# A change to a kernel

A Trainium2 kernel in Tile for eight cores. Each change is traced through the code before it is run; then its result is given, and at the end why.

## The inputs

From the reference program:

~~~python
D_MODEL = 1024
BATCH = 1
SEQ = 1024
DEPTH = 2
N_MIXERS = 2
N_GLA = (DEPTH + 1) // 2
N_DIFF = DEPTH // 2
GLA_HEADS = 4
GLA_DK = D_MODEL // 2
GLA_DV = D_MODEL
GLA_HK = GLA_DK // GLA_HEADS
GLA_HV = GLA_DV // GLA_HEADS
GLA_GATE_RANK = 16
GLA_TAU = 16.0
GLA_CHUNK = 64
DIFF_HEADS = 8
DIFF_HEAD_DIM = D_MODEL // (2 * DIFF_HEADS)
Q_BLOCK = 128
D_FF = -(-8 * D_MODEL // (3 * 256)) * 256
NORM_EPS = 1e-6
SUBLN_EPS = 1e-5
kernel_name = "hybrid_gla_diffattn_swiglu"
_drawn_inputs = setup_float32
def setup_float32(seed: int = 0) -> dict:
    key = jax.random.key(0)
    ks = jax.random.split(key, 20)
    D = D_MODEL
    def w(k, shape, fan_in):
        return jax.random.normal(k, shape, jnp.float32) * fan_in ** -0.5
    def gain(k, shape):
        return 1.0 + 0.02 * jax.random.normal(k, shape, jnp.float32)
    gla_in_w = 2 * GLA_DK + 2 * GLA_DV
    return {
        "x": jax.random.normal(ks[0], (BATCH, SEQ, D), jnp.float32),
        "gla_w_in": w(ks[1], (N_GLA, D, gla_in_w), D),
        "gla_w_gate_a": w(ks[2], (N_GLA, D, GLA_GATE_RANK), D),
        "gla_w_gate_b": w(ks[3], (N_GLA, GLA_GATE_RANK, GLA_DK), GLA_GATE_RANK),
        "gla_b_gate": 0.1 * jax.random.normal(ks[4], (N_GLA, GLA_DK), jnp.float32),
        "gla_norm": gain(ks[5], (N_GLA, GLA_HV)),
        "gla_w_out": w(ks[6], (N_GLA, GLA_DV, D), GLA_DV),
        "diff_w_in": w(ks[7], (N_DIFF, D, 3 * D), D),
        "diff_lam_q1": 0.1 * jax.random.normal(ks[8], (N_DIFF, DIFF_HEAD_DIM), jnp.float32),
        "diff_lam_k1": 0.1 * jax.random.normal(ks[9], (N_DIFF, DIFF_HEAD_DIM), jnp.float32),
        "diff_lam_q2": 0.1 * jax.random.normal(ks[10], (N_DIFF, DIFF_HEAD_DIM), jnp.float32),
        "diff_lam_k2": 0.1 * jax.random.normal(ks[11], (N_DIFF, DIFF_HEAD_DIM), jnp.float32),
        "diff_norm": gain(ks[12], (N_DIFF, 2 * DIFF_HEAD_DIM)),
        "diff_w_out": w(ks[13], (N_DIFF, D, D), D),
        "norm_mixer": gain(ks[14], (DEPTH, D)),
        "norm_ffn": gain(ks[15], (DEPTH, D)),
        "ffn_w_in": w(ks[16], (DEPTH, D, 2 * D_FF), D),
        "ffn_w_out": w(ks[17], (DEPTH, D_FF, D), D_FF),
        "norm_final": gain(ks[18], (D,)),
    }
def setup_float32(seed=0):
    import zlib
    import numpy as np
    out = dict(_drawn_inputs(seed))
    spreads = {}
    factors = {'gla_norm': 3.797,
     'diff_lam_k1': 8.0,
     'diff_lam_q2': 8.0,
     'diff_norm': 6.419,
     'norm_ffn': 2.761,
     'norm_final': 2.902}
    for name, (base, spread) in spreads.items():
        noise = np.random.default_rng([zlib.crc32(name.encode()), seed]).standard_normal(out[name].shape)
        drawn = base * np.exp(spread * noise) if base else spread * noise
        out[name] = __import__('jax').numpy.asarray(drawn.astype(out[name].dtype))
    for name, factor in factors.items():
        out[name] = (out[name] * factor).astype(out[name].dtype)
    return out
def setup_inputs():
    return {k: jnp.asarray(v).astype(jnp.bfloat16) for k, v in setup_float32(0).items()}
~~~

## The kernel

This version passes the check below. Parts that the changes do not touch are left out, as marked.

~~~python
import math
import ml_dtypes
import numpy as np
from concourse import bass, mybir
from concourse.libnrt import ArmIdentity
from concourse.masks import make_identity
from concourse.replica_groups import get_dma_mask_from_physical
BF = mybir.dt.bfloat16
F32 = mybir.dt.float32
ACT = mybir.ActivationFunctionType
ALU = mybir.AluOpType
AX = mybir.AxisListType
GROUPS = [list(range(8))]
LAMBDA_INIT = 0.8 - 0.6 * math.exp(-0.3)
F0 = 256
F1 = 96
def input_shard_spec():
    return {"x": (None, ("core_a", "core_b", "hbm"), None)}
def kernel(tc, ins, outs):
    nc = tc.nc
    out = outs[0]
    pid = nc.sync.partition_id()
    from contextlib import ExitStack
    with ExitStack() as ctx:
        cpool = ctx.enter_context(tc.sbuf_pool(name="consts", bufs=1))
        wpool = ctx.enter_context(tc.sbuf_pool(name="weights", bufs=1))
        apool = ctx.enter_context(tc.sbuf_pool(name="acts", bufs=1))
        ptp = ctx.enter_context(tc.psum_pool(name="ptp", bufs=1))
# ... lines 29 to 33 left out
        def psum_layout(**bufs):
            pstack.close()
            for nme, n in bufs.items():
                mm[nme] = pstack.enter_context(tc.psum_pool(name=f"ps_{nme}", bufs=n, reuse_waits="tile"))
        def bank(dt=F32, shape=None):
            return mm["bank"].tile(shape or [128, 512], dt, name="bank", tag="bank")
        psum_layout(bank=7)
        wsrc = cpool.tile([128, 512], BF, name="wsrc")
        nc.vector.memset(wsrc[:], 0.5)
        def warm(n):
            ps = bank()
            for i in range(n):
                nc.tensor.matmul(ps[:], lhsT=wsrc[:, 0:128], rhs=wsrc[:], start=(i == 0), stop=(i == n - 1))
        warm(5)
        eye = np.eye(128, dtype=np.float32)
        tri_ki = np.triu(np.ones((128, 128), np.float32))
        neg_qk = np.where(np.tril(np.ones((128, 128))) > 0, 0.0, -1e30).astype(np.float32)
        cstb_np = np.concatenate([eye, neg_qk, neg_qk.T, tri_ki], axis=1).astype(ml_dtypes.bfloat16)
        cstb_d = nc.inline_tensor(np.ascontiguousarray(cstb_np))
        cst_d = nc.inline_tensor(np.ascontiguousarray(eye))
        halves = np.zeros((8, 128, 2), np.float32)
        halves[4:, :, 0] = 1.0
        halves[:4, :, 1] = 1.0
        flag_d = nc.inline_tensor(halves)
        cstb = cpool.tile([128, 512], BF, name="cstb")
        vrow = cpool.tile([16, 128], BF, name="vrow")
        nc.scalar.dma_start(out=vrow[:], in_=ins["norm_mixer"].rearrange("a (k p) -> (a k) p", p=128))
        cst = cpool.tile([128, 128], F32, name="cst")
        ident_f = cst[:, 0:128]
        eyeb = cpool.tile([128, 128], BF, name="eyeb")
        ident = eyeb[:]
        make_identity(nc, ident)
        negqk = cstb[:, 128:256]
        negkq = cstb[:, 256:384]
        tri = cstb[:, 384:512]
        def sync_load(out, in_, gate=None):
            ld = nc.sync.dma_start(out=out, in_=in_)
            if gate is not None:
                tc.add_manual_dep(
                    ld.ins,
                    gate.ins.name,
                    mybir.DependencyInfo(mybir.DependencyClass.Sync, mybir.DependencyReason.DATA),
                    reason="weights queue behind the exchange",
                )
            return ld
        xraw = cpool.tile([128, 1024], BF, name="xraw")
        nc.sync.dma_start(out=xraw[:, 0:256], in_=ins["x"][0][:, 0:256])
        nc.sync.dma_start(out=xraw[:, 256:1024], in_=ins["x"][0][:, 256:1024])
        NM = 16
        NV = 20
        vrow2 = cpool.tile([NV, 128], BF, name="vrow2")
        half = pid // 4
        head = pid % 4
        gw = ins["gla_w_in"][0].rearrange("(k p) c -> p k c", p=128)
        wga = wpool.tile([128, 8, 16], BF, name="wga")
        nc.scalar.dma_start(out=wga[:], in_=ins["gla_w_gate_a"][0].rearrange("(k p) c -> p k c", p=128))
        wk = wpool.tile([128, 8, 128], BF, name="wk")
        nc.sync.dma_start(out=wk[:], in_=gw[:, :, bass.ds(head * 128 + 512, 128)])
        flag = cpool.tile([128, 2], F32, name="flag")
        nc.sync.dma_start(out=flag[:], in_=flag_d[bass.ds(pid, 1)].rearrange("o p f -> (o p) f"))
        nc.sync.dma_start(out=vrow2[19:20, :], in_=ins["gla_b_gate"][:, bass.ds(head * 128, 128)])
        wb = wpool.tile([16, 128], BF, name="wb")
        nc.sync.dma_start(out=wb[:], in_=ins["gla_w_gate_b"][0][:, bass.ds(head * 128, 128)])
        nc.sync.dma_start(out=vrow2[0:16, :], in_=ins["norm_ffn"].rearrange("a (k p) -> (a k) p", p=128))
        nc.sync.dma_start(out=vrow2[16:17, :], in_=ins["diff_norm"][:, :])
        nc.sync.dma_start(out=vrow2[17:19, :], in_=ins["gla_norm"].rearrange("a (k p) -> (a k) p", p=128))
        wq = wpool.tile([128, 8, 128], BF, name="wq")
        wv = wpool.tile([128, 8, 256], BF, name="wv")
        wr = wpool.tile([128, 8, 256], BF, name="wr")
        wo_gla = wpool.tile([128, 8, 1024], BF, name="wo_gla", tag="womix")
        dw = ins["diff_w_in"][0].rearrange("(k p) c -> p k c", p=128)
        wdq = wpool.tile([128, 8, 128], BF, name="wdq")
        wdk = wpool.tile([128, 8, 128], BF, name="wdk")
        wdv = wpool.tile([128, 8, 128], BF, name="wdv")
        lam_in = cpool.tile([128, 4, 64], BF, name="lam_in")
        gfin = cpool.tile([128, 1024], BF, name="gfin")
        def load_ffn_in(layer, gate):
            w = ins["ffn_w_in"][layer].rearrange("(k p) c -> p k c", p=128)
            w0 = wpool.tile([128, 8, 2, F0], BF, name=f"fin0_{layer}", tag="fin0")
            w1 = wpool.tile([128, 8, 2, F1], BF, name=f"fin1_{layer}", tag="fin1")
            for u in range(2):
                sync_load(w0[:, :, u, :], w[:, :, bass.ds(pid * 352 + u * 2816, F0)], gate)
            for u in range(2):
                sync_load(w1[:, :, u, :], w[:, :, bass.ds(pid * 352 + u * 2816 + F0, F1)], gate)
            return w0, w1
        def load_ffn_out(layer, t, parts, gate):
            w = ins["ffn_w_out"][layer]
            for r in parts:
                if r < 8:
# ... lines 123 to 137 left out
        ones_f = cpool.tile([128, 128], F32, name="ones_f")
        nc.vector.memset(ones_f[:], 1.0)
        mhalf = cpool.tile([128, 8], F32, name="mhalf")
        nc.vector.memset(mhalf[:], -0.5)
        vcol = cpool.tile([128, NM + NV], F32, name="vcol")
        vps = bank(BF, shape=[128, NM])
        dnorm = cpool.tile([128, 1], F32, name="dnorm")
        nbg = cpool.tile([128, 1], F32, name="nbg")
        def more_vectors():
            vps = ptp.tile([128, NV], BF, name="vps2", tag="tp")
            nc.tensor.transpose(vps[:], vrow2[:], ident[0:NV, 0:NV])
            return vps
        def spread_vectors(vps):
            nc.vector.tensor_copy(vcol[:, NM : NM + NV], vps[:])
            nc.vector.tensor_scalar(nbg[:], vcol[:, 35:36], -1.0, None, ALU.mult)
            nc.vector.tensor_scalar(dnorm[:], vcol[:, 32:33], 1.0 - LAMBDA_INIT, None, ALU.mult)
        def rsqrt(out_ap, in_ap, n, eps):
            nc.gpsimd.tensor_scalar(out_ap, in_ap, 1.0 / n, eps, ALU.mult, ALU.add)
            nc.gpsimd.tensor_tensor(out_ap, out_ap, mhalf[:, 0 : out_ap.shape[-1]], ALU.pow)
        class Gather:
            pass
        phys = {a.logical: a.pa for a in (ArmIdentity(k, n=128) for k in range(128))}
        class Peers:
            def __init__(self, arm):
                self.arm = arm
                self.rank = arm.logical % 8
                self.base = arm.logical - self.rank
            def engines(self, src, dst):
                return get_dma_mask_from_physical(phys[self.base + src].phys, phys[self.base + dst].phys)
            def send(self, cc, out_ap, in_ap, sem, dst, local=None):
                cc.remote_dma(
                    out_ap,
                    in_ap,
                    remote_sem=sem,
                    local_sem=local,
                    pid=phys[self.base + dst].pnc,
                    routing_id=self.arm.pa.rid,
                    dma_engine_mask=self.engines(self.rank, dst),
                )
            def inc(self, srcs):
                return sum(self.engines(r, self.rank).bit_count() for r in srcs)
            def sent(self, dsts):
                return sum(self.engines(self.rank, r).bit_count() for r in dsts)
            def others(self):
                return [self.rank ^ i for i in (1, 2, 3, 0)]
            def group(self):
                g = self.rank - self.rank % 4
                return range(g, g + 4)
        def each_core():
            for arm in tc.SwitchCoreId(engines=[mybir.EngineType.Pool], n=128):
                yield Peers(arm)
        def norm_gather(idx, pieces, produce, finish, gcol, with_rows, mid=None, early=None):
            g = Gather()
            starts = [sum(pieces[:i]) for i in range(len(pieces))]
            where = {k0 + j: (i, j) for i, k0 in enumerate(starts) for j in range(pieces[i])}
            np_ = len(pieces)
            ss = apool.tile([128, np_], F32, name=f"ss{idx}", tag="ss")
            junk = apool.tile([128, 512], BF, name=f"sqj{idx}", tag="sqj")
            xt = apool.tile([128, 8 * 8 * 128], BF, name=f"xt{idx}", tag="xt")
# ... lines 197 to 199 left out
            ]
            npay = 129 if with_rows else 1
            pay = apool.tile([128, npay], F32, name=f"pay{idx}", tag="pay")
            pall = apool.tile([128, 8, npay], F32, name=f"pall{idx}", tag="pall")
            g.ks = [list(range(k0, k0 + n)) for k0, n in zip(starts, pieces)]
            g.tok = lambda k, t: dests[where[k][0]][:, t, where[k][1], :]
            g.mov = lambda k, hh: dests[where[k][0]][:, 4 * hh : 4 * hh + 4, where[k][1], :]
            behind = lambda: None
            with tc.collective(
                replica_groups=GROUPS, shared_outs=[xt[:], pall[:]], sems=np_ + 1
            ) as cc:
                produce(0, 0)
                produce(0, 1)
                for h, (k0, n) in enumerate(zip(starts, pieces)):
# ... lines 214 to 217 left out
                    behind = after
                    if early is not None and h + 1 == np_:
                        early(g)
                    tp = ptp.tile([128, n, 128], BF, name=f"tp{idx}_{h}", tag="tp")
                    for kk in range(n):
                        nc.tensor.transpose(tp[:, kk, :], xb[:, kk * 128 : kk * 128 + 128], ident)
                    if h + 1 < np_:
                        produce(h + 1, 1)
                    nc.scalar.activation(junk[:, 0 : n * 128], xb, ACT.Square, accum_out=ss[:, h : h + 1])
                    mine = apool.tile([128, n, 128], BF, name=f"mine{idx}_{h}", tag=f"mine{h}")
                    c = gcol + k0
                    nc.vector.tensor_tensor(
                        mine[:],
                        tp[:],
                        vcol[:, c : c + n].rearrange("p (n o) -> p n o", o=1).broadcast_to([128, n, 128]),
                        ALU.mult,
                    )
                    inc = cc.remote_dma_broadcast_einops(
                        dests[h].rearrange("p r k t -> p r (k t)"),
                        mine[:].rearrange("p k t -> p (k t)"),
                        remote_sem=cc.sems[h],
                        repeat="R p f -> S p R f",
                    )
                    cc.wait_inc(cc.sems[h], inc, acquire=[dests[h]])
                behind()
                g.piece_trigger = cc.last_trigger
                if mid is not None:
                    mid(g)
                tot = apool.tile([128, 1], F32, name=f"tot{idx}", tag="tot")
                nc.vector.reduce_sum(tot[:], ss[:], axis=AX.X)
                rcol = pay[:, npay - 1 : npay]
                rsqrt(rcol, tot[:], 1024, 1e-6)
                if with_rows:
                    diag = apool.tile([128, 128], F32, name=f"diag{idx}", tag="diag")
                    nc.vector.tensor_scalar(diag[:], ident_f, rcol, None, ALU.mult)
                    rp = ptp.tile([128, 128], F32, name=f"rp{idx}", tag="tp")
                    nc.tensor.matmul(rp[:], lhsT=ones_f[:], rhs=diag[:], start=True, stop=True)
                    nc.vector.tensor_copy(pay[:, 0:128], rp[:])
                inc = cc.remote_dma_broadcast_einops(
                    pall[:], pay[:], remote_sem=cc.sems[np_], repeat="R p f -> S p R f"
                )
                cc.wait_inc(cc.sems[np_], inc, acquire=[pall[:]])
            g.trigger = cc.last_trigger
            g.pall = pall
            g.own = rcol
            g.rcol = lambda t: pall[:, t, npay - 1 : npay]
            g.rows = lambda a, b: pall[:, a:b, 0:128]
            return g
        gstack = ExitStack()
        gpool = gstack.enter_context(tc.sbuf_pool(name="gla", bufs=1))
        rmask = gpool.tile([128, 4, 128], BF, name="rmask")
        Ko = gpool.tile([128, 4, 128], BF, name="Ko")
        A = gpool.tile([128, 4, 128], BF, name="A")
        nc.gpsimd.memset(rmask[:], 1.0)
        nc.gpsimd.memset(rmask[:, :, 0:1], 0.0)
        nc.gpsimd.memset(Ko[:, :, 64:128], 0.0)
        nc.gpsimd.memset(A[:, :, 0:64], 0.0)
        spj = gpool.tile([128, 1], F32, name="spj")
        nc.scalar.activation(spj[:], mhalf[:, 0:1], ACT.Square)
        x0 = gpool.tile([128, 4, 4, 256], BF, name="x0")
        tok = lambda k, t: x0[:, k // 2, t, (k % 2) * 128 : (k % 2) * 128 + 128]
        mov = lambda k: x0[:, k // 2, :, (k % 2) * 128 : (k % 2) * 128 + 128]
        pay0 = gpool.tile([128, 1], F32, name="pay0")
        pall0 = gpool.tile([128, 8, 1], F32, name="pall0")
        ss0 = gpool.tile([128, 2], F32, name="ss0")
        tot0 = gpool.tile([128, 1], F32, name="tot0")
        sq0 = gpool.tile([128, 768], BF, name="sq0")
        with tc.collective(replica_groups=GROUPS, shared_outs=[x0[:], pall0[:]], sems=6) as cc:
            mine = []
            for p in range(4):
                tp = bank(BF, shape=[128, 2, 128])
                for kk in range(2):
                    k = 2 * p + kk
                    nc.tensor.transpose(tp[:, kk, :], xraw[:, k * 128 : k * 128 + 128], ident)
                if p == 0:
                    nc.tensor.transpose(vps[:], vrow[:], ident[0:NM, 0:NM])
                    nc.vector.tensor_copy(vcol[:, 0:NM], vps[:])
                m = gpool.tile([128, 2, 128], BF, name=f"mine0_{p}")
                nc.vector.tensor_tensor(
                    m[:],
                    tp[:],
                    vcol[:, 2 * p : 2 * p + 2].rearrange("p (n o) -> p n o", o=1).broadcast_to([128, 2, 128]),
                    ALU.mult,
                )
                mine.append(m)
            warm(8)
            nc.scalar.activation(sq0[:, 0:256], xraw[:, 0:256], ACT.Square, accum_out=ss0[:, 0:1])
            nc.scalar.activation(sq0[:], xraw[:, 256:1024], ACT.Square, accum_out=ss0[:, 1:2])
            nc.scalar.activation(spj[:], mhalf[:, 0:1], ACT.Softplus)
            nc.vector.reduce_sum(tot0[:], ss0[:], axis=AX.X)
            for peer in each_core():
                for p in range(4):
                    for dst in peer.others():
                        peer.send(
                            cc, x0[:, p, peer.rank % 4, :], mine[p][:].rearrange("p k t -> p (k t)"), cc.sems[p], dst, cc.sems[5]
                        )
                for p in range(4):
                    cc.wait_inc(cc.sems[p], peer.inc(peer.group()), acquire=[x0[:, p]])
                cc.wait_inc(cc.sems[5], 4 * peer.sent(peer.group()), acquire_for_writing=[m[:] for m in mine])
            nc.gpsimd.tensor_scalar(pay0[:], tot0[:], 1.0 / 1024, 1e-6, ALU.mult, ALU.add)
            paid = nc.gpsimd.tensor_tensor(pay0[:], pay0[:], mhalf[:, 0:1], ALU.pow)
            inc = cc.remote_dma_broadcast_einops(
                pall0[:], pay0[:], remote_sem=cc.sems[4], repeat="R p f -> S p R f"
            )
            cc.wait_inc(cc.sems[4], inc, acquire=[pall0[:]])
            begun = cc.last_trigger
        sync_load(wv[:], gw[:, :, bass.ds(head * 256 + 1024, 256)], paid)
        sync_load(wq[:], gw[:, :, bass.ds(head * 128, 128)], begun)
        sync_load(wr[:], gw[:, :, bass.ds(head * 256 + 2048, 256)], begun)
        sync_load(cstb[:, 128:512], cstb_d[:, 128:512], begun)
        sync_load(cst[:], cst_d[:, :], begun)
        for j in range(2):
            sync_load(
                wo_gla[:, 4 * j : 4 * j + 4, :],
                ins["gla_w_out"][0][j * 512 : j * 512 + 512, :].rearrange("(k p) c -> p k c", p=128),
                begun,
            )
        fout = wpool.tile([128, 22, 1024], BF, name="fout_0", tag="fout")
        def fview(t):
            return t[:].rearrange("p c l -> p (c l)")
        S16 = 1.0 / 16.0
        BIG = 1e36
        Sin = gpool.tile([128, 256], BF, name="Sin")
        scc = ctx.enter_context(ExitStack())
        oTm = apool.tile([128, 4, 256], BF, name="oTm", tag="oT")
        ssr = apool.tile([128, 4], F32, name="ssr")
        cc = scc.enter_context(tc.collective(replica_groups=GROUPS, shared_outs=[Sin[:], oTm[:], ssr[:]], sems=4))
        zp = bank(shape=[128, 4, 16])
        kp = bank(shape=[128, 4, 128])
        def project(ps, w, ks_):
            for k in ks_:
                nc.tensor.matmul(ps[:], lhsT=w[:, k, :], rhs=mov(k), start=(k == 0), stop=(k == 7))
        for p in range(4):
            for k in (2 * p, 2 * p + 1):
                for t in range(4):
                    nc.tensor.matmul(
                        zp[:, t, :], lhsT=tok(k, t), rhs=wga[:, k, :], start=(k == 0 and t == 0), stop=(k == 7 and t == 3)
                    )
            if p < 3:
                project(kp, wk, range(2 * p, 2 * p + 2))
            if p == 2:
                vv = more_vectors()
                warm(2)
        rl = gpool.tile([128, 4, 1], F32, name="rl")
        rhi = gpool.tile([128, 4, 1], F32, name="rhi")
        nc.vector.tensor_scalar(rhi[:], pall0[:, 4:8], flag[:, 0:1], None, ALU.mult)
        nc.vector.scalar_tensor_tensor(rl[:], pall0[:, 0:4], flag[:, 1:2], rhi[:], ALU.mult, ALU.add)
        zb = gpool.tile([128, 4, 16], BF, name="zb")
        nc.vector.tensor_tensor(zb[:], zp[:], rl[:].broadcast_to([128, 4, 16]), ALU.mult)
        spread_vectors(vv)
        r2 = gpool.tile([128, 4], F32, name="r2")
        nc.gpsimd.tensor_tensor(r2[:], rl[:, :, 0], rl[:, :, 0], ALU.mult)
        epsr = apool.tile([128, 1], F32, name="epsr")
        nc.gpsimd.tensor_tensor(epsr[:], pay0[:], pay0[:], ALU.mult)
        project(kp, wk, range(6, 8))
        zps = ptp.tile([16, 4, 128], BF, name="zps", tag="tp")
        for t in range(4):
            nc.tensor.transpose(zps[:, t, :], zb[:, t, :], ident)
        zT = gpool.tile([16, 4, 128], BF, name="zT")
        nc.vector.tensor_copy(zT[:], zps[:])
        vz = gpool.tile([128, 4, 256], BF, name="vz")
        vps = [bank(shape=[128, 2, 256]) for _ in range(2)]
        def value(t, ks_=range(8)):
            for k in ks_:
                nc.tensor.matmul(vps[t // 2][:, t % 2, :], lhsT=tok(k, t), rhs=wv[:, k, :], start=(k == 0), stop=(k == 7))
        warm(2)
        value(0, range(4))
        up = bank()
        nc.tensor.matmul(up[:], lhsT=wb[:], rhs=fview(zT), start=True, stop=True)
        value(0, range(4, 8))
        value(1)
        value(2)
        value(3)
        u = gpool.tile([128, 4, 128], F32, name="u")
        nc.scalar.activation(fview(u), up[:], ACT.Softplus, scale=-1.0, bias=nbg[:])
        nc.scalar.activation(spj[:], mhalf[:, 0:1], ACT.Exp)
        C = gpool.tile([128, 4, 128], F32, name="C")
        C4 = C[:].rearrange("p c (b l) -> p c b l", b=2)
        Do = gpool.tile([128, 4, 64], F32, name="Do")
        D = gpool.tile([128, 4, 2, 64], F32, name="D")
        bC = gpool.tile([128, 4, 1], F32, name="bC")
        for h in range(2):
            cs = slice(2 * h, 2 * h + 2)
            flat = slice(256 * h, 256 * h + 256)
            nc.vector.tensor_tensor_scan(fview(C)[:, flat], fview(rmask)[:, flat], fview(u)[:, flat], 0.0, ALU.mult, ALU.add)
            nc.vector.tensor_scalar(bC[:, cs], C[:, cs, 127:128], -S16, None, ALU.mult)
        nc.gpsimd.tensor_tensor(D[:], C4, C4[:, :, :, 31:32].broadcast_to([128, 4, 2, 64]), ALU.subtract)
        nc.gpsimd.tensor_tensor(Do[:], C4[:, :, 0, :], C4[:, :, 1, 31:32].broadcast_to([128, 4, 64]), ALU.subtract)
        bf = lambda nme, shape: gpool.tile(shape, BF, name=nme)
        Eq, Ed, Ekd, Ek = (bf(n, [128, 4, 128]) for n in ("Eq", "Ed", "Ekd", "Ek"))
        Qe, Qp, Qd, Kd, Ke, KeT = (bf(n, [128, 4, 128]) for n in ("Qe", "Qp", "Qd", "Kd", "Ke", "KeT"))
        Eo = bf("Eo", [128, 4, 64])
        dec = gpool.tile([128, 4, 1], F32, name="dec")
        Dh = D[:].rearrange("p c b l -> p (c b l)")
        P = gpool.tile([128, 4], F32, name="P")
        for t in range(2):
            nc.vector.tensor_scalar(vz[:, t, :], vps[0][:, t, :], r2[:, t : t + 1], None, ALU.mult)
        for c in range(4):
            nc.scalar.activation(Ek[:, c, :], C[:, c, :], ACT.Exp, scale=S16, bias=bC[:, c, :])
        for h in range(2):
            cs = slice(2 * h, 2 * h + 2)
            nc.vector.tensor_tensor(Ke[:, cs], Ek[:, cs], kp[:, cs], ALU.mult)
        nc.scalar.activation(dec[:], bC[:], ACT.Exp)
        nc.scalar.activation(fview(Ekd), Dh, ACT.Exp, scale=S16)
        for t in range(2, 4):
            nc.scalar.activation(vz[:, t, :], vps[1][:, t - 2, :], ACT.Copy, scale=r2[:, t : t + 1])
        ktp = ptp.tile([128, 4, 128], BF, name="ktp", tag="tp")
        for c in range(4):
            nc.tensor.transpose(ktp[:, c, :], Ke[:, c, :], ident)
        nc.vector.tensor_copy(KeT[:], ktp[:])
        nc.vector.scalar_tensor_tensor(Kd[:], Ekd[:], BIG, kp[:], ALU.min, ALU.mult)
        qp = bank(shape=[128, 4, 128])
        project(qp, wq, range(2))
        nc.gpsimd.tensor_copy(P[:, 0:1], flag[:, 0:1])
        for c in range(1, 4):
            nc.gpsimd.tensor_tensor(P[:, c : c + 1], P[:, c - 1 : c], dec[:, c - 1, :], ALU.mult)
        S = gpool.tile([128, 2, 256], F32, name="S")
        Sb = bf("Sb", [128, 3, 256])
        Sout = bf("Sout", [128, 256])
        kv = [bank(shape=[128, 2, 256]) for _ in range(2)]
        for c in range(4):
            nc.tensor.matmul(kv[c // 2][:, c % 2, :], lhsT=KeT[:, c, :], rhs=vz[:, c, :], start=True, stop=True)
        nc.scalar.activation(S[:, 0, :], kv[0][:, 0, :], ACT.Copy)
        nc.vector.scalar_tensor_tensor(S[:, 0, :], S[:, 0, :], dec[:, 1, :], kv[0][:, 1, :], ALU.mult, ALU.add)
        nc.vector.scalar_tensor_tensor(S[:, 1, :], S[:, 0, :], dec[:, 2, :], kv[1][:, 0, :], ALU.mult, ALU.add)
        gone = nc.vector.scalar_tensor_tensor(Sout[:], S[:, 1, :], dec[:, 3, :], kv[1][:, 1, :], ALU.mult, ALU.add)
        for peer in each_core():
            peer.send(cc, Sin[:], Sout[:], cc.sems[0], peer.rank ^ 4)
            cc.wait_inc(cc.sems[0], peer.inc([peer.rank ^ 4]), acquire=[Sin[:]])
        fin = load_ffn_in(0, gone)
        project(qp, wq, range(2, 8))
        nc.scalar.activation(Eo[:], Do[:], ACT.Exp, scale=S16)
        nc.scalar.activation(fview(Ed), Dh, ACT.Exp, scale=-S16)
        nc.scalar.activation(Eq[:], C[:], ACT.Exp, scale=-S16)
        nc.vector.tensor_tensor(Ko[:, :, 0:64], Eo[:], kp[:, :, 0:64], ALU.mult)
        nc.vector.scalar_tensor_tensor(Qd[:], Ed[:], BIG, qp[:], ALU.min, ALU.mult)
        nc.vector.tensor_tensor(Qe[:], Eq[:], qp[:], ALU.mult)
        nc.scalar.activation(spj[:], mhalf[:, 0:1], ACT.Silu)
        nc.scalar.activation(Sb[:, 0, :], kv[0][:, 0, :], ACT.Copy)
        for c in range(2):
            nc.scalar.activation(Sb[:, c + 1, :], S[:, c, :], ACT.Copy)
        sr = bf("sr", [128, 4, 256])
        rps = {}
        def gate(c):
            rps[c] = rps[0] if c == 1 else bank(shape=[128, 2, 256])
            for k in range(8):
                nc.tensor.matmul(rps[c][:, c % 2, :], lhsT=tok(k, c), rhs=wr[:, k, :], start=(k == 0), stop=(k == 7))
        def gate_out(c):
            nc.scalar.activation(sr[:, c, :], rps[c][:, c % 2, :], ACT.Silu, scale=rl[:, c, :])
        gate(0)
        pd = bank(shape=[128, 4, 128])
        for c in range(4):
            nc.tensor.matmul(pd[:, c, :], lhsT=Kd[:, c, :], rhs=Qd[:, c, :], start=True, stop=True)
        px = bank(shape=[128, 4, 64])
        for c in range(4):
            nc.tensor.matmul(px[:, c, :], lhsT=Ko[:, c, :], rhs=Qd[:, c, 64:128], start=True, stop=True)
        for b in range(2):
            sl = slice(64 * b, 64 * b + 64)
            nc.vector.tensor_tensor(
                A[sl, :, sl],
                pd[sl, :, sl],
                tri[sl, sl].rearrange("p (o l) -> p o l", o=1).broadcast_to([64, 4, 64]),
                ALU.mult,
            )
        nc.vector.tensor_copy(A[0:64, :, 64:128], px[0:64, :, :])
        for c in range(4):
            nc.scalar.activation(Qp[:, c, :], Qe[:, c, :], ACT.Copy, scale=P[:, c : c + 1])
        nc.vector.reciprocal(epsr[:], epsr[:])
        nc.vector.tensor_scalar(epsr[:], epsr[:], 128e-6, None, ALU.mult)
        gate(1)
        gate_out(0)
        gate_out(1)
        po = [bank(shape=[128, 2, 256]) for _ in range(2)]
        for c in range(4):
            ps = po[c // 2][:, c % 2, :]
# ... lines 493 to 497 left out
        ssg = gpool.tile([128, 4], F32, name="ssg")
# ... lines 499 to 504 left out
        for c in range(4):
            nc.scalar.activation(sq[:], po[c // 2][:, c % 2, :], ACT.Square, accum_out=ssg[:, c : c + 1])
        nc.vector.tensor_tensor(og[:, 0:2, :], po[0][:], sr[:, 0:2, :], ALU.mult)
        for c in range(2, 4):
            gate_out(c)
            oged = nc.vector.tensor_tensor(og[:, c, :], po[1][:, c - 2, :], sr[:, c, :], ALU.mult)
        warm(11)
        for peer in each_core():
            hd = peer.rank % 4
# ... lines 514 to 517 left out
            inc = peer.inc(peer.group())
            cc.wait_inc(cc.sems[2], inc, acquire=[ssr[:]])
            cc.wait_inc(cc.sems[1], inc, acquire=[oTm[:]])
            cc.wait_inc(cc.sems[3], 2 * peer.sent(peer.group()), acquire_for_writing=[og[:], ssg[:]])
        scc.close()
        gstack.close()
        load_ffn_out(0, fout, range(3), oged)
        rh = apool.tile([128, 4], F32, name="rh")
# ... lines 526 to 530 left out
        for h in range(2):
            dg = apool.tile([128, 2, 128], BF, name=f"dg{h}", tag="dg", bufs=2)
# ... lines 533 to 536 left out
        for h in range(2):
# ... lines 538 to 543 left out
            oT.append([apool.tile([128, 2, 128], BF, name=f"oTg{h}{j}") for j in range(2)])
            nc.vector.tensor_scalar(oT[h][0][:], ps[:, 0], vcol[:, 33:34], None, ALU.mult)
            nc.scalar.activation(oT[h][1][:], ps[:, 1], ACT.Copy, scale=vcol[:, 34:35])
        x = cpool.tile([128, 1024], F32, name="xres")
        xb = apool.tile([128, 1024], BF, name="xb")
        class Out:
            def __init__(self, prev, pieces):
                self.prev = prev
                self.pieces = pieces
                ends = [128 * sum(pieces[: i + 1]) for i in range(len(pieces))]
                self.sl = [slice(e - 128 * n, e) for e, n in zip(ends, pieces)]
                self.acc = {}
            def bank(self, p):
                if p not in self.acc:
                    self.acc[p] = bank(shape=[128, 128 * self.pieces[p]])
                return self.acc[p]
            def finish(self, p, want_b=True):
                sl = self.sl[p]
                def after():
                    nc.vector.tensor_tensor(x[:, sl], self.acc[p][:], self.prev[:, sl], ALU.add)
                if want_b:
                    nc.vector.tensor_tensor(xb[:, sl], self.acc[p][:], self.prev[:, sl], ALU.add)
                return xb[:, sl], after
        class GlaOut(Out):
            def produce(self, p, part):
                for r in range(4 * part, 4 * part + 4):
                    nc.tensor.matmul(
                        self.bank(p)[:],
                        lhsT=oT[r // 4][r % 2][:, r // 2 % 2, :],
                        rhs=wo_gla[:, r, self.sl[p]],
                        start=(r == 0),
                        stop=(r == 7),
                    )
        class FfnStart:
            def __init__(self, w0):
                self.w0 = w0
            def __call__(self, g):
                self.pss = {t: bank(shape=[128, 2, F0]) for t in range(5)}
                for t in range(5):
                    for k in g.ks[0]:
                        nc.tensor.matmul(
                            self.pss[t][:], lhsT=g.tok(k, t), rhs=self.w0[:, k], start=(k == 0), stop=(k == 7)
                        )
        def ffn(layer, hg, fin, begun, fout, extra, pieces, loads):
            w0, w1 = fin
            hid = [
                apool.tile([128, 8, F0], BF, name=f"hid0_{layer}", tag="hid0"),
                apool.tile([128, 8, F1], BF, name=f"hid1_{layer}", tag="hid1"),
            ]
            rec = [
                apool.tile([128, 8, F0], BF, name=f"rec0_{layer}", tag="rec0"),
                apool.tile([128, 8, F1], BF, name=f"rec1_{layer}", tag="rec1"),
# ... lines 596 to 598 left out
            def turn(gi):
# ... lines 600 to 602 left out
                dst = apool.tile([128, n, 128], BF, name=f"hT{layer}_{gi}", tag=f"hT{gi}")
# ... lines 604 to 612 left out
            for g, (w, F) in enumerate(((w0, F0), (w1, F1))):
                for ts in (range(5), range(5, 8)):
# ... lines 615 to 624 left out
                    for t in ts:
                        sg = apool.tile([128, F], BF, name=f"sg{layer}_{g}_{t}", tag=f"sg{g}", bufs=3)
# ... lines 627 to 635 left out
                with tc.collective(replica_groups=GROUPS, shared_outs=[rec[g][:]], sems=1) as cc:
                    inc = cc.remote_dma_broadcast_einops(
                        rec[g][:], hid[g][:], remote_sem=cc.sems[0], rearrange="R p S f -> S p R f"
                    )
                    cc.wait_inc(cc.sems[0], inc, acquire=[rec[g][:]])
                loads(g, cc.last_trigger)
            class FfnOut(Out):
                def mms(self, p, ts):
                    for t in ts:
                        nc.tensor.matmul(
                            self.bank(p)[:],
                            lhsT=hT[t],
                            rhs=fout[:, t, self.sl[p]],
                            start=(t == 0),
                            stop=(t == 21),
                        )
                def produce(self, p, part):
                    if p == 0 and part == 0:
                        self.mms(0, range(16))
                        self.mms(1, range(16))
                        turn(2)
                        turn(3)
                    lo = 16 if p < 2 else 0
                    if p > 0:
                        self.mms(p, range(lo, lo + 4) if part == 0 else range(lo + 4, 22))
                    elif part == 0:
                        self.mms(p, range(lo, 22))
# ... lines 663 to 668 left out
        qa = [dpool.tile([128, 1024], BF, name=f"qa{a}") for a in range(2)]
        ka = [dpool.tile([128, 1024], BF, name=f"ka{a}") for a in range(2)]
        MROW = (64, 0)
        vx = dpool.tile([128, 8, 129], BF, name="vx")
        mxp = [dpool.tile([128, 8, 128], BF, name=f"mxp{a}") for a in range(2)]
        def clear():
            for a in range(2):
                lo = slice(64, 128) if a == 0 else slice(0, 64)
                nc.gpsimd.memset(qa[a][lo, :], 0.0)
                nc.gpsimd.memset(ka[a][lo, :], 0.0)
                nc.gpsimd.memset(ka[a][MROW[a] : MROW[a] + 1, :], -1.0)
                nc.gpsimd.memset(mxp[a][:], 0.0)
            nc.gpsimd.memset(vx[:, :, 128:129], 1.0)
        load_ffn_out(0, fout, range(3, 8), h1.trigger)
        def diff_loads(g, trigger):
            if g == 0:
                load_ffn_out(0, fout, range(8, 14), trigger)
                return
            sync_load(wdk[:], dw[:, :, bass.ds(pid * 128 + 1024, 128)], trigger)
            sync_load(wdq[:], dw[:, :, bass.ds(pid * 128, 128)], trigger)
            sync_load(wdv[:], dw[:, :, bass.ds(pid * 128 + 2048, 128)], trigger)
            for i, nme in enumerate(["diff_lam_q1", "diff_lam_k1", "diff_lam_q2", "diff_lam_k2"]):
                sync_load(lam_in[:, i, :], ins[nme][:, :].broadcast_to([128, 64]), trigger)
# ... lines 692 to 695 left out
        def qk_part(h, piece):
            for w, bs, hh in ((wdk, kb, 0), (wdq, qb, 0), (wdk, kb, 1), (wdq, qb, 1)):
                for k in h.ks[piece]:
                    nc.tensor.matmul(bs[hh][:], lhsT=w[:, k, :], rhs=h.mov(k, hh), start=(k == 0), stop=(k == 7))
        def attn_mid(h):
            for piece in range(2):
                qk_part(h, piece)
# ... lines 703 to 705 left out
        wo_diff = wpool.tile([128, 8, 1024], BF, name="wo_diff", tag="womix")
# ... lines 707 to 713 left out
        fout = wpool.tile([128, 22, 1024], BF, name="fout_1", tag="fout")
        load_ffn_out(1, fout, range(14), h2.trigger)
        sync_load(gfin[:], ins["norm_final"].rearrange("(o d) -> o d", o=1).broadcast_to([128, 1024]), h2.trigger)
        lprod = cpool.tile([128, 2, 64], F32, name="lprod")
        nc.vector.tensor_tensor(lprod[:], lam_in[:, 0::2, :], lam_in[:, 1::2, :], ALU.mult)
        lsum = cpool.tile([128, 2], F32, name="lsum")
        nc.vector.reduce_sum(lsum[:], lprod[:], axis=AX.X)
        lexp = cpool.tile([128, 2], F32, name="lexp")
        nc.scalar.activation(lexp[:], lsum[:], ACT.Exp)
        neglam = cpool.tile([128, 1], F32, name="neglam")
# ... lines 724 to 726 left out
        def evac(hh):
            for dst, bs in ((ka, kb), (qa, qb)):
                for a in range(2):
                    pr = slice(64 * a, 64 * a + 64)
                    nc.vector.tensor_tensor(
                        tok4(dst[a][pr, hh * 512 : hh * 512 + 512]),
                        tok4(bs[hh][pr, :]),
                        h2.pall[pr, 4 * hh : 4 * hh + 4, 0:128],
                        ALU.mult,
                    )
        def best(i, a):
            ps = mm["wide"].tile([128, 8, 128], F32, name="wide", tag="wide")
# ... lines 739 to 751 left out
        def rows(i):
            ps = ptp.tile([128, 2, 128], F32, name="mrow", tag="tp")
            for a in range(2):
                nc.tensor.matmul(ps[:, a, :], lhsT=mxp[a][:, i, :], rhs=ident, start=True, stop=True)
            for a in range(2):
                mr = MROW[a]
                nc.scalar.activation(qa[a][mr : mr + 1, i * 128 : i * 128 + 128], ps[mr : mr + 1, a, :], ACT.Copy)
        PT = [dpool.tile([128, 36 * 128], BF, name=f"PT{a}") for a in range(2)]
# ... lines 760 to 778 left out
        od = dpool.tile([128, 8, 128], F32, name="od")
        ORDER = [1, 3, 5, 7, 6, 4, 2, 0]
        GRP = ((0, 4), (4, 6), (6, 8))
        ssd = [dpool.tile([128, b - a], F32, name=f"ssd{a}") for a, b in GRP]
        rsd = dpool.tile([128, 8, 2], F32, name="rsd")
        odT = dpool.tile([128, 8, 128], BF, name="odT")
        pos = {}
        def ssq(n):
            g = 0 if n < 4 else n // 2 - 1
            return ssd[g][:, n - GRP[g][0] : n - GRP[g][0] + 1]
        def values(n):
# ... lines 790 to 797 left out
            if n < 5:
                pos[n] = dpool.tile([128, 2, 129], F32, name=f"pos{n}", tag="pos", bufs=3)
# ... lines 800 to 802 left out
        def recip(n):
            nc.vector.reciprocal(rsd[:, n, :], pos[n][:, :, 128])
        def weigh(n):
            o1 = dpool.tile([128, 128], F32, name=f"o1_{n}", tag="o1", bufs=3)
            eng = nc.gpsimd if n < 5 else nc.vector
            eng.tensor_scalar(o1[:], pos[n][:, 1, 0:128], rsd[:, n, 1:2], neglam[:], ALU.mult, ALU.mult)
            return o1
        def combine(n, o1):
            nc.vector.scalar_tensor_tensor(
                od[:, n, :], pos[n][:, 0, 0:128], rsd[:, n, 0:1], o1[:], ALU.mult, ALU.add
            )
        def square(n):
            sqd = dpool.tile([128, 128], F32, name=f"sqd{n}", tag="sqd", bufs=2)
            nc.vector.scalar_tensor_tensor(
                sqd[:], od[:, n, :], 1.0, od[:, n, :], ALU.mult, ALU.mult, accum_out=ssq(n)
            )
        def subroot(g):
            rsqrt(ssd[g][:], ssd[g][:], 128, 1e-5)
        def subnorm(g):
            lo, hi = GRP[g]
            idx = sorted(range(lo, hi), key=lambda n: ORDER[n])
            otp = ptp.tile([128, 4, 128], BF, name="otp", tag="tp")
            for m, n in enumerate(idx):
                ob = dpool.tile([128, 128], BF, name=f"ob{n}", tag="ob", bufs=3)
# ... lines 827 to 833 left out
        def project_v(c0):
            ps = bank(shape=[128, 4, 128])
            for j in range(4):
                for k in range(8):
                    nc.tensor.matmul(
                        ps[:, j, :], lhsT=h2.tok(k, c0 + j), rhs=wdv[:, k, :], start=(k == 0), stop=(k == 7)
                    )
            for j in range(4):
                nc.scalar.activation(vx[:, c0 + j, 0:128], ps[:, j, :], ACT.Copy, scale=h2.rcol(c0 + j))
# ... lines 843 to 846 left out
        psum_layout(bank=3, wide=2)
# ... lines 848 to 892 left out
        psum_layout(bank=7)
        warm(8)
        oT2 = apool.tile([128, 8, 128], BF, name="oT2", tag="oT")
        with tc.collective(replica_groups=GROUPS, shared_outs=[oT2[:]], sems=1) as cc:
            inc = cc.remote_dma_broadcast_einops(
                oT2[:], odT[:], remote_sem=cc.sems[0], rearrange="R p S f -> S p R f"
            )
            cc.wait_inc(cc.sems[0], inc, acquire=[oT2[:]])
        dstack.close()
        class DiffOut(Out):
            def produce(self, p, part):
                for r in range(4 * part, 4 * part + 4):
                    nc.tensor.matmul(
                        self.bank(p)[:],
                        lhsT=oT2[:, r, :],
                        rhs=wo_diff[:, r, self.sl[p]],
                        start=(r == 0),
                        stop=(r == 7),
                    )
# ... lines 912 to 915 left out
        fss = apool.tile([128, 4], F32, name="fss")
        fj = apool.tile([128, 512], BF, name="fj", tag="sqj")
        ypool = ctx.enter_context(tc.sbuf_pool(name="y", bufs=1, reuse_waits="tile"))
        xg = ypool.tile([128, 1024], F32, name="xg")
        y = [ypool.tile([128, 256], BF, name=f"y{h}") for h in range(4)]
        yall = [ypool.tile([128, 8, 256], BF, name=f"yall{h}") for h in range(4)]
        with tc.collective(replica_groups=GROUPS, shared_outs=[t[:] for t in yall], sems=4) as cc:
# ... lines 923 to 931 left out
            ftot = apool.tile([128, 1], F32, name="ftot")
# ... lines 933 to 939 left out
            for peer in each_core():
                for h in range(4):
                    peer.send(cc, yall[h][:, peer.rank, :], y[h][:], cc.sems[h], 0)
                if peer.rank == 0:
                    for h in range(4):
                        cc.wait_inc(cc.sems[h], peer.inc(range(8)), acquire=[yall[h][:]])
        ov = out[0].rearrange("(r p) f -> p r f", p=128)
        with tc.If(pid == 0):
# ... lines 948 to 950 left out
~~~

## The check

Each version is built for the chip and then run in the instruction-level simulator with its race detector on. The run must end, and the outputs must be finite and agree with the reference within bounds. A version can fail by a data race, a semaphore race, a deadlock, NaN or inf, wrong values, a read of memory that it has not written, or a refusal by the build. The simulator fills memory that was never written with NaN and refuses most reads of bytes that still belong to an earlier tile. Tile gives a tile its slot at its first write; tiles of one tag take their slots in the order in which the code first writes them, while other ready work may be reordered; a deadlock over slots is found when the kernel is built.

## Change 1, to the kernel above

~~~diff
--- before.py
+++ after.py
@@ -15,7 +15,7 @@
 F0 = 256
 F1 = 96
 def input_shard_spec():
-    return {"x": (None, ("core_a", "core_b", "hbm"), None)}
+    return {"x": (None, "core_a", None)}
 def kernel(tc, ins, outs):
     nc = tc.nc
     out = outs[0]
@@ -56,6 +56,12 @@
         halves[:4, :, 1] = 1.0
         flag_d = nc.inline_tensor(halves)
         cstb = cpool.tile([128, 512], BF, name="cstb")
+        xh = wpool.tile([128, 4, 1024], BF, name="xh")
+        xd = ins["x"][0].rearrange("(t p) c -> p t c", p=128)
+        xraw = cpool.tile([128, 1024], BF, name="xraw")
+        cols = [slice(256 * p, 256 * p + 256) for p in range(4)]
+        nc.scalar.dma_start(out=xh[:, :, cols[0]], in_=xd[:, :, cols[0]])
+        nc.sync.dma_start(out=xraw[:], in_=ins["x"][0][bass.ds((pid % 4) * 128, 128), :])
         vrow = cpool.tile([16, 128], BF, name="vrow")
         nc.scalar.dma_start(out=vrow[:], in_=ins["norm_mixer"].rearrange("a (k p) -> (a k) p", p=128))
         cst = cpool.tile([128, 128], F32, name="cst")
@@ -76,9 +82,9 @@
                     reason="weights queue behind the exchange",
                 )
             return ld
-        xraw = cpool.tile([128, 1024], BF, name="xraw")
-        nc.sync.dma_start(out=xraw[:, 0:256], in_=ins["x"][0][:, 0:256])
-        nc.sync.dma_start(out=xraw[:, 256:1024], in_=ins["x"][0][:, 256:1024])
+        nc.scalar.dma_start(out=xh[:, :, cols[1]], in_=xd[:, :, cols[1]])
+        for p in range(2, 4):
+            nc.sync.dma_start(out=xh[:, :, cols[p]], in_=xd[:, :, cols[p]])
         NM = 16
         NV = 20
         vrow2 = cpool.tile([NV, 128], BF, name="vrow2")
@@ -178,8 +184,6 @@
                 return sum(self.engines(r, self.rank).bit_count() for r in srcs)
             def sent(self, dsts):
                 return sum(self.engines(self.rank, r).bit_count() for r in dsts)
-            def others(self):
-                return [self.rank ^ i for i in (1, 2, 3, 0)]
             def group(self):
                 g = self.rank - self.rank % 4
                 return range(g, g + 4)
@@ -274,53 +278,40 @@
         nc.gpsimd.memset(A[:, :, 0:64], 0.0)
         spj = gpool.tile([128, 1], F32, name="spj")
         nc.scalar.activation(spj[:], mhalf[:, 0:1], ACT.Square)
-        x0 = gpool.tile([128, 4, 4, 256], BF, name="x0")
-        tok = lambda k, t: x0[:, k // 2, t, (k % 2) * 128 : (k % 2) * 128 + 128]
-        mov = lambda k: x0[:, k // 2, :, (k % 2) * 128 : (k % 2) * 128 + 128]
+        xT = gpool.tile([128, 8, 4, 128], BF, name="xT")
+        tok = lambda k, t: xT[:, k, t, :]
+        mov = lambda k: xT[:, k]
         pay0 = gpool.tile([128, 1], F32, name="pay0")
         pall0 = gpool.tile([128, 8, 1], F32, name="pall0")
-        ss0 = gpool.tile([128, 2], F32, name="ss0")
         tot0 = gpool.tile([128, 1], F32, name="tot0")
-        sq0 = gpool.tile([128, 768], BF, name="sq0")
-        with tc.collective(replica_groups=GROUPS, shared_outs=[x0[:], pall0[:]], sems=6) as cc:
-            mine = []
-            for p in range(4):
-                tp = bank(BF, shape=[128, 2, 128])
-                for kk in range(2):
-                    k = 2 * p + kk
-                    nc.tensor.transpose(tp[:, kk, :], xraw[:, k * 128 : k * 128 + 128], ident)
-                if p == 0:
-                    nc.tensor.transpose(vps[:], vrow[:], ident[0:NM, 0:NM])
-                    nc.vector.tensor_copy(vcol[:, 0:NM], vps[:])
-                m = gpool.tile([128, 2, 128], BF, name=f"mine0_{p}")
-                nc.vector.tensor_tensor(
-                    m[:],
-                    tp[:],
-                    vcol[:, 2 * p : 2 * p + 2].rearrange("p (n o) -> p n o", o=1).broadcast_to([128, 2, 128]),
-                    ALU.mult,
-                )
-                mine.append(m)
-            warm(8)
-            nc.scalar.activation(sq0[:, 0:256], xraw[:, 0:256], ACT.Square, accum_out=ss0[:, 0:1])
-            nc.scalar.activation(sq0[:], xraw[:, 256:1024], ACT.Square, accum_out=ss0[:, 1:2])
+        sq0 = gpool.tile([128, 1024], BF, name="sq0")
+        with tc.collective(replica_groups=GROUPS, shared_outs=[pall0[:]], sems=1) as cc:
+            nc.scalar.activation(sq0[:], xraw[:], ACT.Square, accum_out=tot0[:])
             nc.scalar.activation(spj[:], mhalf[:, 0:1], ACT.Softplus)
-            nc.vector.reduce_sum(tot0[:], ss0[:], axis=AX.X)
-            for peer in each_core():
-                for p in range(4):
-                    for dst in peer.others():
-                        peer.send(
-                            cc, x0[:, p, peer.rank % 4, :], mine[p][:].rearrange("p k t -> p (k t)"), cc.sems[p], dst, cc.sems[5]
-                        )
-                for p in range(4):
-                    cc.wait_inc(cc.sems[p], peer.inc(peer.group()), acquire=[x0[:, p]])
-                cc.wait_inc(cc.sems[5], 4 * peer.sent(peer.group()), acquire_for_writing=[m[:] for m in mine])
             nc.gpsimd.tensor_scalar(pay0[:], tot0[:], 1.0 / 1024, 1e-6, ALU.mult, ALU.add)
             paid = nc.gpsimd.tensor_tensor(pay0[:], pay0[:], mhalf[:, 0:1], ALU.pow)
             inc = cc.remote_dma_broadcast_einops(
-                pall0[:], pay0[:], remote_sem=cc.sems[4], repeat="R p f -> S p R f"
+                pall0[:], pay0[:], remote_sem=cc.sems[0], repeat="R p f -> S p R f"
             )
-            cc.wait_inc(cc.sems[4], inc, acquire=[pall0[:]])
+            cc.wait_inc(cc.sems[0], inc, acquire=[pall0[:]])
             begun = cc.last_trigger
+        for p in range(4):
+            tp = bank(BF, shape=[128, 2, 4, 128])
+            for kk in range(2):
+                k = 2 * p + kk
+                for t in range(4):
+                    nc.tensor.transpose(tp[:, kk, t, :], xh[:, t, k * 128 : k * 128 + 128], ident)
+            if p == 0:
+                nc.tensor.transpose(vps[:], vrow[:], ident[0:NM, 0:NM])
+                nc.vector.tensor_copy(vcol[:, 0:NM], vps[:])
+            for kk in range(2):
+                k = 2 * p + kk
+                if p > 1 and kk == 1:
+                    nc.scalar.activation(xT[:, k], tp[:, kk], ACT.Copy, scale=vcol[:, k : k + 1])
+                else:
+                    nc.vector.tensor_scalar(xT[:, k], tp[:, kk], vcol[:, k : k + 1], None, ALU.mult)
+            if p < 3:
+                warm(1)
         sync_load(wv[:], gw[:, :, bass.ds(head * 256 + 1024, 256)], paid)
         sync_load(wq[:], gw[:, :, bass.ds(head * 128, 128)], begun)
         sync_load(wr[:], gw[:, :, bass.ds(head * 256 + 2048, 256)], begun)
@@ -347,17 +338,13 @@
         def project(ps, w, ks_):
             for k in ks_:
                 nc.tensor.matmul(ps[:], lhsT=w[:, k, :], rhs=mov(k), start=(k == 0), stop=(k == 7))
-        for p in range(4):
-            for k in (2 * p, 2 * p + 1):
-                for t in range(4):
-                    nc.tensor.matmul(
-                        zp[:, t, :], lhsT=tok(k, t), rhs=wga[:, k, :], start=(k == 0 and t == 0), stop=(k == 7 and t == 3)
-                    )
-            if p < 3:
-                project(kp, wk, range(2 * p, 2 * p + 2))
-            if p == 2:
-                vv = more_vectors()
-                warm(2)
+        vv = more_vectors()
+        for k in range(8):
+            for t in range(4):
+                nc.tensor.matmul(
+                    zp[:, t, :], lhsT=tok(k, t), rhs=wga[:, k, :], start=(k == 0 and t == 0), stop=(k == 7 and t == 3)
+                )
+        project(kp, wk, range(4))
         rl = gpool.tile([128, 4, 1], F32, name="rl")
         rhi = gpool.tile([128, 4, 1], F32, name="rhi")
         nc.vector.tensor_scalar(rhi[:], pall0[:, 4:8], flag[:, 0:1], None, ALU.mult)
@@ -369,7 +356,6 @@
         nc.gpsimd.tensor_tensor(r2[:], rl[:, :, 0], rl[:, :, 0], ALU.mult)
         epsr = apool.tile([128, 1], F32, name="epsr")
         nc.gpsimd.tensor_tensor(epsr[:], pay0[:], pay0[:], ALU.mult)
-        project(kp, wk, range(6, 8))
         zps = ptp.tile([16, 4, 128], BF, name="zps", tag="tp")
         for t in range(4):
             nc.tensor.transpose(zps[:, t, :], zb[:, t, :], ident)
@@ -380,11 +366,10 @@
         def value(t, ks_=range(8)):
             for k in ks_:
                 nc.tensor.matmul(vps[t // 2][:, t % 2, :], lhsT=tok(k, t), rhs=wv[:, k, :], start=(k == 0), stop=(k == 7))
-        warm(2)
-        value(0, range(4))
         up = bank()
         nc.tensor.matmul(up[:], lhsT=wb[:], rhs=fview(zT), start=True, stop=True)
-        value(0, range(4, 8))
+        project(kp, wk, range(4, 8))
+        value(0)
         value(1)
         value(2)
         value(3)
~~~

### Trace

1. The diff in order.
   - `input_shard_spec`: the sequence axis of x is cut by `core_a` alone.
   - Loads: new `xh` (wpool, [128,4,1024] BF), `xd`, `cols`; `xraw` becomes one load at row `(pid % 4) * 128`; four loads fill `xh`.
   - `others` is removed.
   - `x0`, `ss0` and the `mine0_*` tiles go; `xT` comes; `sq0` grows to 1024 columns.
   - The first collective drops from six semaphores to one and shares only `pall0`.
   - A loop of transposes fills `xT` through `bank` tiles; `tok` and `mov` read `xT`.
   - `more_vectors`, the `zp` matmuls, `project(kp, ...)`, `up` and `value(0)` are reordered, and the two `warm(2)` calls go.

2. Shapes and shards. Previously three axes cut 1024 rows into eight blocks of 128. One binary axis leaves 512 rows, so `"(t p) c -> p t c"` with p=128 gives t=4, matching `xh`. Does a core get the right half? The old code placed the block of rank r at `peer.rank % 4` within `group()`, and the output is rearranged as `"(r p) f"`. The shard number thus equals the rank, and `core_a`, listed first, is its leading part: `pid // 4`. Pids 0–3 hold rows 0–511 and pids 4–7 hold rows 512–1023. `xraw` for pid 5 takes local rows 128–255, global rows 640–767, its old block. For pid 7 the slice is 384–511, in bounds. `nc.sync` issues it and `pid` comes from `nc.sync.partition_id()`.

3. Does each byte of `xh` have a writer before it is read? `cols[0]` and `cols[1]` come on the scalar queue, `cols[2]` and `cols[3]` on sync. Their ranges 0–255, 256–511, 512–767 and 768–1023 do not overlap. Each is [128,4,256], with partitions leading on the SBUF side. The transposes read `xh[:, t, k * 128 : ...]`: for p=0, columns 0–255; for p=2, 512–767; for p=3, 768–1023. Tile tracks these RAW dependences and emits the waits, so DMA completion order on a queue need not be assumed.

4. The transposes. `bank(BF, shape=[128, 2, 4, 128])` takes 2·4·128·2 = 2048 bytes, exactly one bank. Each transpose writes 128 bf16 elements starting on a multiple of 256 bytes. The Trainium skill's PSUM page says two-byte transposes write word pairs and overwrite; with even aligned runs every element lands at its own address. A later transpose clearing accumulation bits does not erase earlier data, and no group accumulates in this bank.

5. Could DVE and ACT collide in that bank? At p=2 and p=3, DVE reads `tp[:, 0]` while ACT reads `tp[:, 1]`. That would be a conflict if unordered, but both are accesses to one PSUM tile, and Tile serializes a same-bank pair of two engines within a tensor. The possible race is therefore closed by the tile dependency. Both instructions have one PSUM input, an fp32 `[128,1]` scalar and a bf16 SBUF output.

6. Is `vcol` ready? At p=0, `nc.tensor.transpose(vps[:], vrow[:], ...)` and `tensor_copy(vcol[:, 0:NM], vps[:])` precede the first use of `vcol[:, k : k + 1]` in program order. The list called `vps` is bound only later, so the name still means the [128,16] bank tile. For k=0, 5 and 7, the DVE, ACT and ACT choices are not all right: `p > 1 and kk == 1` selects ACT only for k=5 and k=7.

7. Step 6 needs its engine split corrected: k=5 belongs to p=2 with kk=1 and k=7 to p=3 with kk=1, so those two are ACT and the other six, k=0 included, are DVE. The eight writes cover `xT[:, 0]` through `xT[:, 7]`, with layout [k,t,token]. `tok(k,t)` is [128,128] and `mov(k)` is [128,4,128], so a matmul streams 512 columns into `kp`, one full bank.

8. Statistics. `accum_out=tot0[:]` sums 1024 squares in fp32, replacing two partial sums and a reduction. Pool turns it into `pay0`. The broadcast increments `cc.sems[0]`, whose `inc` is returned for that send, and `wait_inc` waits for it while acquiring `pall0`. With `sems=1`, no other send of this collective uses that semaphore. The removed x0 sends went with their four arrival waits and the `cc.sems[5]` wait protecting `mine`; no printed reader of either remains. `paid` and `begun` are bound before the gated loads.

9. Is `others` still called? The printed later sends use `rank ^ 4` or destination 0. Lines 514–517 are left out; their waits use `peer.group()`, so nothing printed shows a call.

10. PSUM slots. First writes on tag `bank` go tp0, vps, warm, tp1, warm, tp2, warm, tp3, zp, kp, up, then the two value banks. Each tp is released after its scaled copies, vps after the copy, warm after its matmul. The copies need only `vcol` and earlier writes. The seven slots can hold zp, kp, up and two value banks together; zp is released after `zb`, up after Softplus. Moving `up` earlier makes PE wait for `zT`, which needs `zb`, `zp` and `pall0`; `pall0` needs the load of `xraw`, the memset of `mhalf` and the ACT, Pool and remote path, none waiting on those PE instructions. No cycle appears.

11. Single-slot tag `tp` in `ptp`: vps2 is written, `spread_vectors(vv)` reads it, then `zps` is written, later `ktp`. Code order agrees with the slot order. The reader needs no later PE work.

12. Accumulation. `zp` starts only at k=0,t=0 and stops at k=7,t=3. `kp` starts in `project(kp, wk, range(4))` at k=0 and finishes in range(4, 8), before `Ke` reads it. The `up` group between them lies in another live bank. `value(0)` finishes before `value(1)` starts in the shared bank, so clearing bits then cannot spoil a partial sum.

13. Space. Growth is `xh` 8192 + `sq0` 512 − `mine` 2048 − small = about 6.6 KB in the GLA phase.
   - wpool: 91648 + 8192 = 99840 bytes.
   - cpool: about 13440.
   - apool, from printed tiles: about 51040 (xt 16384, pall 4128, hT 5632, hid and rec 11264 among them).
   - gpool: about 44000, `sq` unseen, taken as 512.
   The sum is about 208320 against about 208 KiB on the skill's SBUF page. In the attention phase, printed dpool tiles come to about 45600 (PT 18432, qa and ka 8192), giving about 209900. That fits by roughly 3 KB, but `best`, `prob` and `values` are partly left out, so the total cannot be completed. A refusal remains possible.

14. The printed addresses, values and waits close. The riskiest new access is the DVE/ACT pair on one bank, closed by both reading the same tile `tp`, which Tile serializes; the riskiest unclosed quantity is attention-phase space for `xh`, resident throughout. With no printed line overrunning the limit, the forecast is a pass, with a build refusal for space as the main alternative.

Verdict before the run: it passes the check (chance of passing: 75 in 100).

### Result

The version passed the check.

## Why change 1 passed

A near version read memory that it had not written, or went out of bounds:

~~~text
concourse.bass_interp.WorkerFailure: Worker process crashed during simulation: 3 (exit code 1), 6 (exit code 1)
Worker 3 raised RuntimeError: Attempt to read data for sbuf tensor x0_178 (id: 35) accessed memory that's uninitialized
(The other workers' errors are in this exception's `raised`, and on stderr.)
~~~

From that version to this one (the hunks that bear on the fault; 3 others are left out):

~~~diff
--- before.py
+++ after.py
@@ -16,5 +16,5 @@
 F1 = 96
 def input_shard_spec():
-    return {"x": (None, ("core_a", "core_b", "hbm"), None)}
+    return {"x": (None, "core_a", None)}
 def kernel(tc, ins, outs):
     nc = tc.nc
@@ -57,4 +57,10 @@
         flag_d = nc.inline_tensor(halves)
         cstb = cpool.tile([128, 512], BF, name="cstb")
+        xh = wpool.tile([128, 4, 1024], BF, name="xh")
+        xd = ins["x"][0].rearrange("(t p) c -> p t c", p=128)
+        xraw = cpool.tile([128, 1024], BF, name="xraw")
+        cols = [slice(256 * p, 256 * p + 256) for p in range(4)]
+        nc.scalar.dma_start(out=xh[:, :, cols[0]], in_=xd[:, :, cols[0]])
+        nc.sync.dma_start(out=xraw[:], in_=ins["x"][0][bass.ds((pid % 4) * 128, 128), :])
         vrow = cpool.tile([16, 128], BF, name="vrow")
         nc.scalar.dma_start(out=vrow[:], in_=ins["norm_mixer"].rearrange("a (k p) -> (a k) p", p=128))
@@ -77,7 +83,7 @@
                 )
             return ld
-        xraw = cpool.tile([128, 1024], BF, name="xraw")
-        nc.sync.dma_start(out=xraw[:, 0:256], in_=ins["x"][0][:, 0:256])
-        nc.sync.dma_start(out=xraw[:, 256:1024], in_=ins["x"][0][:, 256:1024])
+        nc.scalar.dma_start(out=xh[:, :, cols[1]], in_=xd[:, :, cols[1]])
+        for p in range(2, 4):
+            nc.sync.dma_start(out=xh[:, :, cols[p]], in_=xd[:, :, cols[p]])
         NM = 16
         NV = 20
@@ -179,6 +185,4 @@
             def sent(self, dsts):
                 return sum(self.engines(self.rank, r).bit_count() for r in dsts)
-            def others(self):
-                return [self.rank ^ i for i in (1, 2, 3)]
             def group(self):
                 g = self.rank - self.rank % 4
@@ -275,51 +279,38 @@
         spj = gpool.tile([128, 1], F32, name="spj")
         nc.scalar.activation(spj[:], mhalf[:, 0:1], ACT.Square)
-        x0 = gpool.tile([128, 4, 4, 256], BF, name="x0")
-        tok = lambda k, t: x0[:, k // 2, t, (k % 2) * 128 : (k % 2) * 128 + 128]
-        mov = lambda k: x0[:, k // 2, :, (k % 2) * 128 : (k % 2) * 128 + 128]
+        xT = gpool.tile([128, 8, 4, 128], BF, name="xT")
+        tok = lambda k, t: xT[:, k, t, :]
+        mov = lambda k: xT[:, k]
         pay0 = gpool.tile([128, 1], F32, name="pay0")
         pall0 = gpool.tile([128, 8, 1], F32, name="pall0")
-        ss0 = gpool.tile([128, 2], F32, name="ss0")
         tot0 = gpool.tile([128, 1], F32, name="tot0")
-        sq0 = gpool.tile([128, 768], BF, name="sq0")
-        with tc.collective(replica_groups=GROUPS, shared_outs=[x0[:], pall0[:]], sems=6) as cc:
-            mine = []
-            for p in range(4):
-                tp = bank(BF, shape=[128, 2, 128])
-                for kk in range(2):
-                    k = 2 * p + kk
-                    nc.tensor.transpose(tp[:, kk, :], xraw[:, k * 128 : k * 128 + 128], ident)
-                if p == 0:
-                    nc.tensor.transpose(vps[:], vrow[:], ident[0:NM, 0:NM])
-                    nc.vector.tensor_copy(vcol[:, 0:NM], vps[:])
-                m = gpool.tile([128, 2, 128], BF, name=f"mine0_{p}")
-                nc.vector.tensor_tensor(
-                    m[:],
-                    tp[:],
-                    vcol[:, 2 * p : 2 * p + 2].rearrange("p (n o) -> p n o", o=1).broadcast_to([128, 2, 128]),
-                    ALU.mult,
-                )
-                mine.append(m)
-            warm(8)
-            nc.scalar.activation(sq0[:, 0:256], xraw[:, 0:256], ACT.Square, accum_out=ss0[:, 0:1])
-            nc.scalar.activation(sq0[:], xraw[:, 256:1024], ACT.Square, accum_out=ss0[:, 1:2])
+        sq0 = gpool.tile([128, 1024], BF, name="sq0")
+        with tc.collective(replica_groups=GROUPS, shared_outs=[pall0[:]], sems=1) as cc:
+            nc.scalar.activation(sq0[:], xraw[:], ACT.Square, accum_out=tot0[:])
             nc.scalar.activation(spj[:], mhalf[:, 0:1], ACT.Softplus)
-            nc.vector.reduce_sum(tot0[:], ss0[:], axis=AX.X)
-            for peer in each_core():
-                for p in range(4):
-                    for dst in peer.others():
-                        peer.send(
-                            cc, x0[:, p, peer.rank % 4, :], mine[p][:].rearrange("p k t -> p (k t)"), cc.sems[p], dst, cc.sems[5]
-                        )
-                for p in range(4):
-                    cc.wait_inc(cc.sems[p], peer.inc(peer.others()), acquire=[x0[:, p]])
-                cc.wait_inc(cc.sems[5], 4 * peer.sent(peer.others()), acquire_for_writing=[m[:] for m in mine])
             nc.gpsimd.tensor_scalar(pay0[:], tot0[:], 1.0 / 1024, 1e-6, ALU.mult, ALU.add)
             paid = nc.gpsimd.tensor_tensor(pay0[:], pay0[:], mhalf[:, 0:1], ALU.pow)
             inc = cc.remote_dma_broadcast_einops(
-                pall0[:], pay0[:], remote_sem=cc.sems[4], repeat="R p f -> S p R f"
+                pall0[:], pay0[:], remote_sem=cc.sems[0], repeat="R p f -> S p R f"
             )
-            cc.wait_inc(cc.sems[4], inc, acquire=[pall0[:]])
+            cc.wait_inc(cc.sems[0], inc, acquire=[pall0[:]])
             begun = cc.last_trigger
+        for p in range(4):
+            tp = bank(BF, shape=[128, 2, 4, 128])
+            for kk in range(2):
+                k = 2 * p + kk
+                for t in range(4):
+                    nc.tensor.transpose(tp[:, kk, t, :], xh[:, t, k * 128 : k * 128 + 128], ident)
+            if p == 0:
+                nc.tensor.transpose(vps[:], vrow[:], ident[0:NM, 0:NM])
+                nc.vector.tensor_copy(vcol[:, 0:NM], vps[:])
+            for kk in range(2):
+                k = 2 * p + kk
+                if p > 1 and kk == 1:
+                    nc.scalar.activation(xT[:, k], tp[:, kk], ACT.Copy, scale=vcol[:, k : k + 1])
+                else:
+                    nc.vector.tensor_scalar(xT[:, k], tp[:, kk], vcol[:, k : k + 1], None, ALU.mult)
+            if p < 3:
+                warm(1)
         sync_load(wv[:], gw[:, :, bass.ds(head * 256 + 1024, 256)], paid)
         sync_load(wq[:], gw[:, :, bass.ds(head * 128, 128)], begun)
~~~

Filling the operand that `tok` and `mov` read was the place most likely to break. In the near version, `others` returned `[self.rank ^ i for i in (1, 2, 3)]`, so a core never sent to itself. Its slice `x0[:, p, peer.rank % 4, :]` had no writer. The count used the same list, `peer.inc(peer.others())`, so the acquire could be met with that quarter unwritten. The message names `x0_178` as uninitialized; workers 3 and 6 would lack slots 2 and 1. The reader is not named; it is likely a `zp` matmul through `tok`. In the earlier passing kernel the `0` in `(1, 2, 3, 0)` supplied the self send, counted over `peer.group()`.

The new version drops `x0` and its sends. Each core loads four 128-row blocks into `xh`. `for t in range(4)` inside `for kk in range(2)` inside `for p in range(4)` transposes all 32 blocks, and the scaled copies write `xT[:, k]` for k=0 to 7. Every slice, the core's own included, has a local writer that Tile orders before the matmuls.

The deciding rule, that never-written memory may in most cases not be read, comes from the checker and its message; the missing writer is in the code.

The trace in hindsight. Steps 3 and 7 decided it: `xh` and then `xT` are fully written.

Step 6 is false: "choices are not all right". The condition gives k=0 DVE and k=5 and 7 ACT, all as intended; step 7 then states the split correctly.

Step 8 is false: "`wait_inc` waits for it". The call only declares the count; later readers of `pall0`, such as the `rhi` computation, wait.

Step 2 inferred how `core_a` maps to `pid // 4`; the pass supports it. Step 10's list of first writes leaves out the bank of the opening `warm(5)`, which comes before tp0; its conclusion does not change. Steps 9 and 13 leaned on left-out lines. Growth recounts to 8192 + 512 - 2048 - 8 = 6648 bytes, and the pass settles that the build finds space. No simulator pass settles the chip.

To carry over. When an exchange is replaced by local loads, check that every block index the later matmuls read, the core's own included, has a writer; a semaphore count drawn from the same peer list as the sends cannot reveal a missing block.
